# A change to a kernel

A Trainium2 kernel in raw Bass. Each change is traced through the code before it is run; then its result is given, and at the end why.

## The inputs

From the reference program:

~~~python
D_MODEL = 1024
BATCH = 1
SEQ = 1024
DEPTH = 1
GRID_W = 64
N_MIXERS = 3
HEAD_DIM = 64
D_FF = 4 * D_MODEL
D_PLE = 256
NA_HEADS = D_MODEL // HEAD_DIM
NA_KH_MAX = 8
NA_KW = 16
GQA_HEADS = D_MODEL // HEAD_DIM
GQA_KV_HEADS = GQA_HEADS // 4
GQA_GROUP = GQA_HEADS // GQA_KV_HEADS
Q_BLOCK = 128
ROPE_THETA = 10000.0
ML_HEADS = 8
ML_DV = D_MODEL // ML_HEADS
ML_DQK = ML_DV // 2
ML_CHUNK = 64
N_A = (DEPTH + N_MIXERS - 1) // N_MIXERS
N_B = (DEPTH + N_MIXERS - 2) // N_MIXERS
N_C = DEPTH // N_MIXERS
DN_ALPHA = (2 * DEPTH) ** 0.25
DN_BETA = (8 * DEPTH) ** -0.25
EPS = 1e-6
kernel_name = 'hybrid_natten_gqa_mlstm_encoder'
~~~

The reference program's inputs, by name, type and shape:

~~~text
x: float32 [1, 1024, 1024]
p: float32 [1, 1, 1024, 256]
na_w_qkv: float32 [1, 1024, 3072]
na_rpb: float32 [1, 16, 15, 31]
na_w_o: float32 [1, 1024, 1024]
gq_w_qkv: float32 [0, 1024, 1536]
gq_q_norm: float32 [0, 64]
gq_k_norm: float32 [0, 64]
gq_w_o: float32 [0, 1024, 1024]
ml_w_in: float32 [0, 1024, 3104]
ml_b_gates: float32 [0, 32]
ml_norm_g: float32 [0, 1024]
ml_w_o: float32 [0, 1024, 1024]
ln1_g: float32 [1, 1024]
ln1_b: float32 [1, 1024]
w_ff1: float32 [1, 1024, 4096]
w_ff2: float32 [1, 4096, 1024]
ln2_g: float32 [1, 1024]
ln2_b: float32 [1, 1024]
w_ple_gate: float32 [1, 1024, 1024]
w_ple_proj: float32 [1, 256, 1024]
~~~

## The kernel

This version passes the check below. Parts that the changes do not touch are left out, as marked.

~~~python
from contextlib import ExitStack
import numpy as np
import concourse.bass as bass
from concourse import mybir
P = 128
D = 1024
T = 1024
HEAD = 64
HEADS = D // HEAD
PAIRS = HEADS // 2
GRID_W = 64
ROWS = T // GRID_W
KH, KW = 8, 16
GC = 8
GROUPS = T // P
KC = D // P
HALF = 512
DR, DC = 2 * KH - 1, 2 * KW - 1
NB = 3 * P
FF = 4 * D
# ... lines 21 to 27 left out
ACT = mybir.ActivationFunctionType
V_, K_, Q_ = range(3)
W_COLUMN = {V_: 2 * D, K_: D, Q_: 0}
PASSES = ((0, 0), (0, 1), (1, 0))
UNITS = 2 * GROUPS
STEPS = UNITS + 4
GROUP_MMS = KC * len(PASSES)
# ... lines 35 to 52 stand in the diff
    out = []
    for d in blocks_of(g):
        if out and (g + d) % 4:
            out[-1][1] += 1
        else:
            out.append([d, 1])
    return out
def pv_units_at(s):
    out = []
    for h in range(2):
        for k in range(GROUPS):
            if s == GROUPS * h + min(k + 1, GROUPS - 1) + 4:
                out.append((h, k))
# ... lines 66 to 70 left out
def build_program(nc, x, p, w_qkv, rpb, w_o, ln1_g, ln1_b, w_ff1, w_ff2, ln2_g, ln2_b, w_gate, w_proj, mask, out):
    with ExitStack() as ctx:
        S = Shared()
        S.raw = ctx.enter_context(nc.sbuf_tensor("weight_raw", [P, 4, D], F32))
        S.ident = ctx.enter_context(nc.sbuf_tensor("identity", [P, P], F32))
        S.act = [ctx.enter_context(nc.sbuf_tensor(f"act_T_{n}", [P, KC, T], F32R)) for n in ("hi", "lo")]
        S.ps = [ctx.enter_context(nc.psum_tensor(f"bank{i}", [P, HALF], F32)) for i in range(8)]
        S.oT = nc.dram_tensor("attention_T", [PAIRS, P, T], F32).ap()
        S.rpb_rows = nc.dram_tensor("rpb_rows", [GC, HEADS, DR, 3 * GC], F32).ap()
        S.rpb_stored = ctx.enter_context(nc.semaphore("rpb_rows_stored"))
        S.raw_in, S.wo_in, S.ff_in = ([ctx.enter_context(nc.semaphore(f"{n}_raw_in{i}")) for i in range(4)]
                                      for n in ("qkv", "w_o", "mlp"))
        S.x1 = nc.dram_tensor("x_after_attention", [GROUPS, P, D], F32).ap()
# ... lines 84 to 91 left out
def transpose_input(nc, S, x, w_qkv, rpb):
    with ExitStack() as ctx:
        xin = ctx.enter_context(nc.sbuf_tensor("x_tokens", [P, GROUPS, D], F32))
# ... lines 95 to 97 left out
        turned = ctx.enter_context(nc.semaphore("x_turned"))
# ... lines 99 to 111 left out
        def _(pool):
            for c in range(GC):
                src = bass.AP(rpb.tensor, rpb.offset + KW - 1 - GC - c, [[DC, HEADS * DR], [1, 3 * GC]])
                pool.dma_start(S.rpb_rows[c].rearrange("h r w -> (h r) w"), src).then_inc(S.rpb_stored, 16)
# ... lines 116 to 120 left out
        def _(pe):
            pe.wait_ge(ident_ready, 1)
            for n, (g, q) in enumerate(tiles):
# ... lines 124 to 126 left out
                for i in range(4):
                    k = 4 * q + i
                    last = nc.tensor.transpose(S.ps[n % 8][:, i * P:(i + 1) * P], xin[:, g, k * P:(k + 1) * P],
                                               S.ident[:, :])
                last.then_inc(turned, 1)
# ... lines 132 to 136 left out
        def _(act):
            for n, (g, q) in enumerate(tiles):
                act.wait_ge(turned, n + 1)
                nc.scalar.activation(dest(0, g, q), tile(n), ACT.Copy).then_inc(hi_done, 1)
        @block.vector
        def _(dve):
            for n, (g, q) in enumerate(tiles):
                dve.wait_ge(hi_done, n + 1)
                nc.vector.tensor_tensor(dest(1, g, q), tile(n), dest(0, g, q).bitcast(F32),
                                        ALU.subtract).then_inc(lo_done, 1)
# ... lines 147 to 149 left out
def attention(nc, S, w_qkv, mask, w_o):
    with ExitStack() as ctx:
        def sb(name, shape, dt=F32):
            return ctx.enter_context(nc.sbuf_tensor(name, shape, dt))
        def sem(name):
            return ctx.enter_context(nc.semaphore(name))
        w = [sb(f"w_{n}", [P, 2, KC, P], F32R) for n in ("hi", "lo")]
        q_st = sb("q_hi_lo", [P, 2, 2, T], F32R)
        k_st = [sb(f"k_{n}_twice", [P, 2, 2, T], F32R) for n in ("hi", "lo")]
        v_T = sb("v_T", [P, T])
        v_cat = sb("v_hi_lo", [P, 2, GROUPS, 2, 2, HEAD], F32R)
# ... lines 161 to 168 left out
        spare = sb("spare", [P, 1])
        prob = sb("probabilities", [P, 4, NB])
        pT = [sb(f"prob_T_{n}", [P, 4, NB], F32R) for n in ("hi", "lo")]
        o_low = sb("out_low_part", [P, 2, HALF])
        o_st = sb("out_T", [P, T])
        w_hi = sem("w_hi_done")
        w_lo = sem("w_lo_done")
# ... lines 176 to 182 stand in the diff
        bias_ready = sem("bias_ready")
        score_full = sem("score_full")
        score_done = sem("score_done")
# ... lines 186 to 191 stand in the diff
        pv_done = sem("pv_done")
        low_done = sem("out_low_done")
        out_done = sem("out_done")
# ... lines 195 to 201 stand in the diff
            base = buf[:, slot, (1 - first) * P:(2 - first) * P]
            return bass.AP(base.tensor, base.offset, [list(base.ap[0]), [NB - P, count], [1, P]])
        def pairs_loop(eng, body):
            with eng.Fori(0, PAIRS // 2 - 1) as it:
                for par in range(2):
                    body(2 * it + par, par, True, True)
            body(PAIRS - 2, 0, True, False)
            body(PAIRS - 1, 1, False, False)
        @block.sync
        def _(sp):
# ... lines 212 to 216 left out
            def load_bias(h, offset, built):
                built = value(built)
                for qr in range(ROWS):
# ... lines 220 to 223 left out
                    src = bass.AP(S.rpb_rows.tensor, start, [[HEADS * DR * 3 * GC, GC], [1, KH * 3 * GC]])
                    sp.dma_start(bias_in[qr * GC:(qr + 1) * GC, h, r0:r0 + KH, :].rearrange("p r w -> p (r w)"), src)\
# ... lines 226 to 239 left out
            def body(j, par, more, loads):
                if loads:
                    column = value(j * P + 2 * P)
                    for kind in range(3):
                        split = value(3 * j + (3 + kind + 1))
                        sp.wait_ge(w_hi, split)
                        sp.wait_ge(w_lo, split)
# ... lines 247 to 258 left out
        def _(pool):
            nc.gpsimd.memset(bias_in[:, :, :, :], MASKED).then_inc(bias_reset, 1)
            pool.wait_ge(mask_loaded, 16)
            def split(slot, kind, count):
                pool.wait_ge(w_hi, count)
                nc.gpsimd.tensor_tensor(w[1][:, slot, :, :], S.raw[:, kind, :].rearrange("p (k n) -> p k n", k=KC),
                                        w[0][:, slot, :, :].bitcast(F32), ALU.subtract).then_inc(w_lo, 1)
            def build_bias(h, loads):
                pool.wait_ge(bias_loaded[h], loads)
                src = bias_in[:, h, :, :].rearrange("p r (d c) -> p d r c", d=3)
                shape = dict(d=3, r=ROWS)
                nc.gpsimd.tensor_tensor(bias_inner[:, h, :].rearrange("p (d r c) -> p d r c", **shape), src,
                                        col_mask[:, :].rearrange("p (d r c) -> p d r c", **shape), ALU.add)
                nc.gpsimd.tensor_copy(bias_full[:, h, :].rearrange("p (d r c) -> p d r c", **shape), src)\
                    .then_inc(bias_ready, 1)
            split(0, V_, 1)
            split(1, K_, 2)
            for h in range(2):
                build_bias(h, 16 * ROWS)
            split(0, Q_, 3)
            split(1, V_, 4)
            def body(j, par, more, loads):
                if more:
                    split((par + 1 + K_) % 2, K_, 3 * j + (3 + K_ + 1))
                    split((par + 1 + Q_) % 2, Q_, 3 * j + (3 + Q_ + 1))
                    pool.wait_ge(score_done, UNITS * j + (GROUPS + 2))
                    build_bias(0, 16 * ROWS * j + 2 * 16 * ROWS)
                if loads:
                    split(par % 2, V_, 3 * j + (6 + V_ + 1))
                if more:
                    pool.wait_ge(score_done, UNITS * j + (UNITS + 2))
# ... lines 290 to 292 left out
        def _(act):
            def split(slot, kind, loads):
                act.wait_ge(S.raw_in[kind], loads)
                nc.scalar.activation(w[0][:, slot, :, :], S.raw[:, kind, :].rearrange("p (k n) -> p k n", k=KC),
                                     ACT.Copy).then_inc(w_hi, 1)
            def evac(par, jn, gi):
                kind, t = gi // 2, gi % 2
                if kind == V_:
                    return
                act.wait_ge(proj_full, 6 * jn + (gi + 1))
                dst = q_st if kind == Q_ else k_st[0]
                for h in range(2):
# ... lines 305 to 325 stand in the diff
                n = P * len(blocks_of(g))
                act.wait_ge(score_done, UNITS * j + (u + 1 + 2))
                nc.scalar.activation(prob[:, u % 4, 0:n], score[:, u % 2, 0:n], ACT.Exp, scale=-1.0,
                                     bias=nmax[:, u % 4:u % 4 + 1],
                                     accum_out=total[:, u % 4:u % 4 + 1]).then_inc(exp_done, 1)
            def out_low(j, h, b):
                act.wait_ge(pv_done, UNITS * j + (GROUPS * h + (5 if b == 0 else 8) + 3))
                act.wait_ge(out_done, 4 * j + (2 * h + b + 1))
                nc.scalar.activation(o_low[0:HEAD, b, :], out_ps[b][HEAD:P, :], ACT.Copy).then_inc(low_done, 1)
            act.sem_inc(exp_done, 2)
            split(0, V_, 16)
            split(1, K_, 16)
# ... lines 338 to 344 stand in the diff
            for gi in (4, 5):
# ... lines 346 to 368 stand in the diff
            def evac(par, jn, gi):
                kind, t = gi // 2, gi % 2
                cols = slice(t * HALF, (t + 1) * HALF)
                src = proj_ps[gi % 2]
                if kind == V_:
                    dve.wait_ge(proj_full, 6 * jn + (gi + 1))
                    nc.vector.tensor_copy(v_T[:, cols], src[:, :]).then_inc(proj_free, 1)
                    return
                dve.wait_ge(proj_hi, 8 * jn + (2 * (gi - 2) + 2))
                low, high = slice(0, HEAD), slice(HEAD, P)
                if kind == Q_:
                    for own, other, h in ((low, high, 0), (high, low, 1)):
                        last = nc.vector.scalar_tensor_tensor(
                            out=q_st[other, par, h, cols], in0=src[own, :], scalar=Q_SCALE,
                            in1=q_st[own, par, h, cols].bitcast(F32), op0=ALU.mult, op1=ALU.subtract)
                    last.then_inc(proj_free, 1)
                    return
# ... lines 386 to 413 stand in the diff
                h, g = u // GROUPS, u % GROUPS
                n = P * len(blocks_of(g))
                table = bias_inner[:, h, :]
                if g == 0:
                    dve.wait_ge(bias_ready, 2 * j + (h + 1 + 2))
                    table = bias_full[:, h, P:NB]
                elif g == GROUPS - 1:
                    table = bias_full[:, h, 0:2 * P]
                dve.wait_ge(score_full, UNITS * j + (u + 1))
                if u:
                    sum_reciprocal(j, u - 1)
                else:
                    dve.wait_ge(exp_done, UNITS * j + (u + 1))
# ... lines 427 to 430 left out
            def sum_reciprocal(j, u):
                dve.wait_ge(exp_done, UNITS * j + (u + 1 + 2))
                nc.vector.reciprocal(recip[:, u % 4:u % 4 + 1], total[:, u % 4:u % 4 + 1]).then_inc(recip_done, 1)
            def normalise(j, u):
                n = P * len(blocks_of(u % GROUPS))
                dve.wait_ge(recip_done, UNITS * j + (u + 1))
                nc.vector.tensor_scalar(prob[:, u % 4, 0:n], prob[:, u % 4, 0:n], recip[:, u % 4:u % 4 + 1], None,
                                        ALU.mult).then_inc(prob_ready, 1)
            def out_sum(j, h, b):
                if h == 0 and b == 0:
                    dve.wait_ge(out_stored, 16 * j + 16)
                dve.wait_ge(low_done, 4 * j + (2 * h + b + 1))
                nc.vector.tensor_tensor(o_st[HEAD * h:HEAD * (h + 1), b * HALF:(b + 1) * HALF],
                                        out_ps[b][0:HEAD, :], o_low[0:HEAD, b, :], ALU.add).then_inc(out_done, 1)
            for credit, n in ((proj_free, 2), (score_done, 2), (turned_lo, 2), (out_done, 2)):
                dve.sem_inc(credit, n)
# ... lines 447 to 469 stand in the diff
            def project(par, jn, first, last):
                for m in range(first, last):
                    gi, i = divmod(m, GROUP_MMS)
                    kind, t = gi // 2, gi % 2
                    k, (wp, ap) = i // len(PASSES), PASSES[i % len(PASSES)]
                    if i == 0:
# ... lines 476 to 498 stand in the diff
                h, g = u // GROUPS, u % GROUPS
                keys = blocks_of(g)
# ... lines 501 to 517 stand in the diff
                queries = [q for q in (k - 1, k, k + 1) if 0 <= q < GROUPS]
                for b in range(2):
                    mine = [q for q in queries if q // 4 == b]
                    if not mine:
                        continue
                    for part in range(2):
                        at = mine[0] - (k - 1)
                        mm = nc.tensor.matmul(
                            out_ps[b][:, (mine[0] - 4 * b) * P:(mine[-1] + 1 - 4 * b) * P],
                            v_cat[:, par, k, h, :, :].rearrange("p a d -> p (a d)"),
                            pT[part][:, k % 4, at * P:(at + len(mine)) * P],
                            start=(part == 0 and k == (0 if b == 0 else 3)),
                            stop=(part == 1 and k == (4 if b == 0 else 7)), skip_group_check=True)
                mm.then_inc(pv_done, 1)
# ... lines 532 to 538 stand in the diff
                    if more and s < FILL_STEPS:
# ... lines 540 to 549 stand in the diff
    src = bass.AP(a.tensor, a.offset + row * width + column, [[width, P], [P * width, rows], [1, cols]])
    return sp.dma_start(S.raw[:, slot, :].rearrange("p (k n) -> p k n", k=rows), src)
def broadcast_row(a):
    return bass.AP(a.tensor, a.offset, [[0, P], [1, D]])
LN_STEPS = 6
def layer_norm_start(nc, dve, row, stats, mv, chain, at):
    for h in range(2):
        nc.vector.bn_stats(stats[:, h, :], row[:, h * HALF:(h + 1) * HALF]).then_inc(chain, 1)
    dve.wait_ge(chain, at + 2)
    nc.vector.memset(mv[:, 5:6], 0.0)
    nc.vector.bn_aggr(mv[:, 0:2], stats[:, :, :]).then_inc(chain, 1)
    dve.wait_ge(chain, at + 3)
    nc.vector.tensor_scalar_add(mv[:, 2:3], mv[:, 1:2], EPS).then_inc(chain, 1)
def layer_norm_finish(nc, dve, row, mv, gain, chain, at):
    nc.vector.reciprocal(mv[:, 4:5], mv[:, 3:4]).then_inc(chain, 1)
    dve.wait_ge(chain, at + 5)
    nc.vector.tensor_scalar(row, row, mv[:, 0:1], mv[:, 4:5], ALU.subtract, ALU.mult).then_inc(chain, 1)
    dve.wait_ge(chain, at + 6)
    return nc.vector.tensor_tensor(row, row, gain, ALU.mult)
def output_projection(nc, S, x, w_o, ln_g, ln_b, p, w_proj):
    with ExitStack() as ctx:
        def sb(name, shape, dt=F32):
            return ctx.enter_context(nc.sbuf_tensor(name, shape, dt))
        def sem(name):
            return ctx.enter_context(nc.semaphore(name))
# ... lines 575 to 595 left out
        turned = sem("x1_turned")
        turned_hi = sem("x1_T_hi_done")
        turned_lo = sem("x1_T_lo_done")
# ... lines 599 to 608 left out
        def _(sp):
            def value(v):
                return in_register(sp, v)
            def load(t, par):
                place, split, read = value(t * P), value(t + 1), value(2 * t + 2)
                place_x = value(t * (GC * D))
                sp.wait_ge(o_lo, split)
# ... lines 616 to 640 left out
        def _(pool):
            pool.sem_inc(o_lo, 2)
            def split(t, par):
                pool.wait_ge(o_hi, t + 1)
                nc.gpsimd.tensor_tensor(o_part[1][:, par, :, :], o_raw[:, par, :, :],
                                        o_part[0][:, par, :, :].bitcast(F32), ALU.subtract).then_inc(o_lo, 1)
            split(0, 0)
            pool.wait_ge(ln_in, 32)
            def body(t, par, nth):
                if not (isinstance(t, int) and t == GROUPS - 1):
                    split(t + 1, 1 - par)
# ... lines 652 to 655 left out
        def _(act):
            def split(t, par, nth):
                act.wait_ge(o_in[par], 16 * nth + 16)
                act.wait_ge(y_full, 2 * t + 2)
                nc.scalar.activation(o_part[0][:, par, :, :], o_raw[:, par, :, :], ACT.Copy).then_inc(o_hi, 1)
            def turned_tile(t, par):
                for q in range(2):
                    act.wait_ge(turned, 2 * t + (q + 1))
                    nc.scalar.activation(S.act[0][:, 4 * q:4 * q + 4, bass.ds(t * P, P)], x1_T_tile(par, q),
                                         ACT.Copy).then_inc(turned_hi, 1)
            split(0, 0, 0)
            for n in range(KC):
                act.wait_ge(S.wo_in[n % 4], 16 * (n // 4 + 1))
                nc.scalar.activation(wo[0][:, n, :], S.raw[:, n % 4, :], ACT.Copy).then_inc(wo_hi, 1)
            def body(t, par, nth):
                if not (isinstance(t, int) and t == GROUPS - 1):
                    split(t + 1, 1 - par, nth + par)
                act.wait_ge(chain, LN_STEPS * t + 4)
                nc.scalar.activation(mv[:, par, 3:4], mv[:, par, 2:3], ACT.Sqrt).then_inc(deviation, 1)
                if not (isinstance(t, int) and t == 0):
                    turned_tile(t - 1, 1 - par)
                if isinstance(t, int) and t == GROUPS - 1:
                    turned_tile(t, par)
            tiles_loop(act, body)
        @block.vector
        def _(dve):
            for credit, n in ((y_free, 4), (turned_lo, 4)):
                dve.sem_inc(credit, n)
            for n in range(KC):
                dve.wait_ge(wo_hi, n + 1)
                nc.vector.tensor_tensor(wo[1][:, n, :], S.raw[:, n % 4, :], wo[0][:, n, :].bitcast(F32),
                                        ALU.subtract).then_inc(wo_lo, 1)
            dve.wait_ge(ln_in, 32)
            def body(t, par, nth):
# ... lines 690 to 692 left out
                for h in range(2):
                    cols = slice(h * HALF, (h + 1) * HALF)
                    dve.wait_ge(y_full, 2 * t + (h + 1 + 4))
                    nc.vector.scalar_tensor_tensor(out=row[:, cols], in0=xin[:, par, cols], scalar=ALPHA,
                                                   in1=S.ps[2 * par + h][:, :], op0=ALU.mult, op1=ALU.add)\
# ... lines 698 to 702 left out
                if not (isinstance(t, int) and t == 0):
                    turned_tile(t - 1, 1 - par)
                if isinstance(t, int) and t == GROUPS - 1:
                    turned_tile(t, par)
            def turned_tile(t, par):
                for q in range(2):
                    dve.wait_ge(turned_hi, 2 * t + (q + 1))
                    nc.vector.tensor_tensor(S.act[1][:, 4 * q:4 * q + 4, bass.ds(t * P, P)], x1_T_tile(par, q),
                                            S.act[0][:, 4 * q:4 * q + 4, bass.ds(t * P, P)].bitcast(F32),
                                            ALU.subtract).then_inc(turned_lo, 1)
            tiles_loop(dve, body)
        @block.tensor
        def _(pe):
            pe.sem_inc(y_full, 4)
            def turn(t, par):
                pe.wait_ge(x1_ready, t + 1)
                for q in range(2):
                    pe.wait_ge(turned_lo, 2 * t + (q + 1))
                    for i in range(4):
                        k = 4 * q + i
                        mm = nc.tensor.transpose(S.ps[4 + 2 * par + q][:, i * P:(i + 1) * P],
                                                 x1[:, par, k * P:(k + 1) * P], S.ident[:, :])
                    mm.then_inc(turned, 1)
            def body(t, par, nth):
                first = isinstance(t, int) and t == 0
# ... lines 728 to 730 left out
                for k in range(KC):
                    if first:
                        pe.wait_ge(wo_lo, k + 1)
                    for h in range(2):
                        for n, (wp, ap) in enumerate(PASSES):
                            mm = nc.tensor.matmul(S.ps[2 * par + h][:, :], o_part[ap][:, par, k, :],
                                                  wo[wp][:, k, h * HALF:(h + 1) * HALF],
                                                  start=(k == 0 and n == 0), stop=(k == KC - 1 and n == 2))
                        if k == KC - 1:
                            mm.then_inc(y_full, 1)
                if not first:
# ... lines 742 to 745 left out
BLOCK_CHUNKS = 4
# ... lines 747 to 754 left out
def mlp(nc, S, p, w_ff1, w_ff2, ln_g, ln_b, w_gate, w_proj, out):
    with ExitStack() as ctx:
        def sb(name, shape, dt=F32):
            return ctx.enter_context(nc.sbuf_tensor(name, shape, dt))
        def sem(name):
            return ctx.enter_context(nc.semaphore(name))
# ... lines 761 to 764 left out
        gated = sb("gated", [P, 2, HALF])
        relu = sb("relu", [P, 2, HALF])
# ... lines 767 to 780 left out
        relu_done = sem("relu_done")
        square = sem("square_done")
# ... lines 783 to 794 left out
        GROUPS1 = 2 * BLOCK_CHUNKS
# ... lines 796 to 801 left out
        def _(sp):
            def value(v):
                return in_register(sp, v)
            def load_gate(half, i):
                load_rows(sp, S, i, w_gate, 2 * i * P, 2, HALF, half * HALF).then_inc(S.ff_in[i], 16)
            def load_ff1(c, column):
                src = bass.AP(w_ff1.tensor, column, [[FF, P], [P * FF, KC], [1, P]])
                sp.dma_start(S.raw[:, c, :].rearrange("p (k n) -> p k n", k=KC), src).then_inc(S.ff_in[c], 16)
# ... lines 810 to 823 left out
            def body(b, last):
                row = value(b * (BLOCK_CHUNKS * P * D))
                for c in range(BLOCK_CHUNKS):
                    place = value(row + c * P * D)
                    split = value(8 * b + (c + 4 + 7))
                    sp.wait_ge(w_lo, split)
                    sp.dma_start(S.raw[:, c, :], bass.AP(w_ff2.tensor, place, [[D, P], [1, D]]))\
                      .then_inc(S.ff_in[c], 16)
                if last:
# ... lines 833 to 836 left out
                for c in range(BLOCK_CHUNKS):
                    place = value(b * (BLOCK_CHUNKS * P) + (BLOCK_CHUNKS + c) * P)
                    split = value(8 * b + (8 + c + 7))
                    sp.wait_ge(w_lo, split)
# ... lines 841 to 856 left out
        def _(pool):
            def low(dst, hi, slot, count):
                pool.wait_ge(w_hi, count)
                nc.gpsimd.tensor_tensor(dst, S.raw[:, slot, :], hi.bitcast(F32), ALU.subtract).then_inc(w_lo, 1)
            for m in range(PC + 8):
                low(target(1, m), target(0, m), m % 2 if m < PC else (m - PC) % 4, m + 1)
            for c in range(2):
                low(block_target(1, 6 + c), block_target(0, 6 + c), c, W_BLOCK + c + 1)
            def body(b, last):
                for i in range(GROUPS1 + 1):
# ... lines 867 to 876 stand in the diff
                pool.wait_ge(scaled, t + 1)
                nc.gpsimd.tensor_tensor(y[:, t, :], y[:, t, :], S.raw[:, 1, :], ALU.add).then_inc(out_ready, 1)
        @block.scalar
        def _(act):
            def high(dst, slot, loads):
                act.wait_ge(S.ff_in[slot], loads)
                nc.scalar.activation(dst, S.raw[:, slot, :], ACT.Copy).then_inc(w_hi, 1)
            P_LOADS = (16, 16, 64, 64)
            for m in range(PC):
                high(target(0, m), m, 16)
            for n in range(4):
                act.wait_ge(p_turned, n + 1)
                nc.scalar.activation(hid[0][:, n % 2, (n // 2) * HALF:(n // 2 + 1) * HALF], S.ps[4 + n][:, :],
                                     ACT.Copy).then_inc(p_hi, 1)
            for i in range(4):
                high(target(0, PC + i), i, P_LOADS[i] + 16)
# ... lines 893 to 899 left out
            for i in range(4):
                if i < 3:
                    act.wait_ge(wg_used, i + 1)
                high(target(0, PC + 4 + i), i, P_LOADS[i] + 32)
            for c in range(2):
                high(block_target(0, 6 + c), c, P_LOADS[c] + 48)
            sigmoids(1)
            def body(b, last):
                for i in range(GROUPS1 + 1):
                    for s, after in enumerate(SPLIT_AFTER):
                        if after == i and not (last and s >= 6):
                            kind, c = IN_BLOCK[s]
                            if kind == "ff1" and s >= 6:
                                act.wait_ge(ff1_full, GROUPS1 * b + (4 + 2 * (c - 2) + 2))
                            loads = {0: 4, 1: 5}[0 if kind == "ff1" else 1] + (2 if c >= 4 else 0)
                            slot = c % 4
                            high(block_target(0, s), slot, 32 * b + (P_LOADS[slot] + 16 * (loads - 1)))
                    if i < GROUPS1:
                        act.wait_ge(ff1_full, GROUPS1 * b + (i + 1 + 4))
                        act.wait_ge(hid_lo, GROUPS1 * b + (i + 1 + 2))
                        nc.scalar.activation(relu[:, i % 2, :], S.ps[i % 4][:, :], ACT.Relu).then_inc(relu_done, 1)
                        act.wait_ge(square, GROUPS1 * b + (i + 1))
                        nc.scalar.activation(hid[0][:, i // 2, (i % 2) * HALF:(i % 2 + 1) * HALF], relu[:, i % 2, :],
                                             ACT.Copy).then_inc(hid_hi, 1)
# ... lines 924 to 928 left out
        def _(dve):
            for credit, n in ((gate_done, 2), (hid_lo, 4), (y_added, 4)):
                dve.sem_inc(credit, n)
            for n in range(4):
                dve.wait_ge(p_hi, n + 1)
                cols = slice((n // 2) * HALF, (n // 2 + 1) * HALF)
                nc.vector.tensor_tensor(hid[1][:, n % 2, cols], S.ps[4 + n][:, :], hid[0][:, n % 2, cols].bitcast(F32),
                                        ALU.subtract).then_inc(p_lo, 1)
            for u in range(2 * GROUPS):
                half, t = divmod(u, GROUPS)
                cols = slice(half * HALF, (half + 1) * HALF)
                dve.wait_ge(sigmoid, u + 1)
                dve.wait_ge(ple_full, u + 1)
                nc.vector.tensor_tensor(gated[:, u % 2, :], gated[:, u % 2, :], S.ps[2 + u % 2][:, :], ALU.mult)\
                    .then_inc(product, 1)
                dve.wait_ge(y_in[t], 16)
                dve.wait_ge(product, u + 1)
                nc.vector.scalar_tensor_tensor(out=y[:, t, cols], in0=y[:, t, cols], scalar=ALPHA,
                                               in1=gated[:, u % 2, :], op0=ALU.mult, op1=ALU.add)\
# ... lines 948 to 953 stand in the diff
                                            hid[0][:, i // 2, cols].bitcast(F32), ALU.subtract).then_inc(hid_lo, 1)
                for n in range(TILES2):
                    t, h = divmod(n, 2)
                    cols = slice(h * HALF, (h + 1) * HALF)
                    dve.wait_ge(ff2_full, TILES2 * b + (n + 1))
                    nc.vector.tensor_tensor(y[:, t, cols], y[:, t, cols], S.ps[4 + n % 4][:, :], ALU.add)\
                        .then_inc(y_added, 1)
                    if last and h == 1:
# ... lines 962 to 970 left out
        def _(pe):
            pe.sem_inc(ff1_full, 4)
            for n in range(4):
                c, th = n % 2, n // 2
                pe.wait_ge(S.ff_in[2 + th], 64)
                for i in range(4):
                    mm = nc.tensor.transpose(S.ps[4 + n][:, i * P:(i + 1) * P],
                                             S.raw[:, 2 + th, i * PLE + c * P:i * PLE + (c + 1) * P], S.ident[:, :])
                mm.then_inc(p_turned, 1)
            def gate_columns(part, k):
                return wb[part][:, k // 2, (k % 2) * HALF:(k % 2 + 1) * HALF]
            for u in range(2 * GROUPS):
                half, t = divmod(u, GROUPS)
                tokens = slice(t * P, (t + 1) * P)
                pe.wait_ge(gate_done, u + 1)
                for k in range(KC):
                    if t == 0 and k % 2 == 0:
                        pe.wait_ge(w_lo, PC + 4 * half + k // 2 + 1)
                    for n, (wp, ap) in enumerate(PASSES):
                        mm = nc.tensor.matmul(S.ps[u % 2][:, :], S.act[ap][:, k, tokens], gate_columns(wp, k),
                                              start=(k == 0 and n == 0), stop=(k == KC - 1 and n == 2))
                    if u == GROUPS - 1 and k % 2 and k < KC - 1:
                        mm.then_inc(wg_used, 1)
                mm.then_inc(gate_full, 1)
                if u == 0:
                    pe.wait_ge(p_lo, 4)
                for k in range(PC):
                    for n, (wp, ap) in enumerate(PASSES):
                        mm = nc.tensor.matmul(S.ps[2 + u % 2][:, :], hid[ap][:, k, tokens],
                                              hid[wp][:, PC + k, half * HALF:(half + 1) * HALF],
                                              start=(k == 0 and n == 0), stop=(k == PC - 1 and n == 2))
                mm.then_inc(ple_full, 1)
            pe.wait_ge(gate_done, 2 * GROUPS + 2)
            def body(b, last):
                for i in range(GROUPS1):
# ... lines 1006 to 1008 left out
                    pe.wait_ge(hid_lo, GROUPS1 * b + (i + 1))
                    for k in range(KC):
                        for n, (wp, ap) in enumerate(PASSES):
                            mm = nc.tensor.matmul(S.ps[i % 4][:, :], w1[wp][:, c % 2, k, :],
                                                  S.act[ap][:, k, th * HALF:(th + 1) * HALF],
                                                  start=(k == 0 and n == 0), stop=(k == KC - 1 and n == 2))
                    mm.then_inc(ff1_full, 1)
                for n in range(TILES2):
# ... lines 1017 to 1019 left out
                    if n in (0, TILES2 // 2):
                        pe.wait_ge(hid_lo, GROUPS1 * b + (GROUPS1 - 1 + (n > 0) + 4))
                    pe.wait_ge(y_added, TILES2 * b + (n + 1))
                    for k in range(BLOCK_CHUNKS):
                        for i, (wp, ap) in enumerate(PASSES):
                            mm = nc.tensor.matmul(S.ps[4 + n % 4][:, :], hid[ap][:, k, t * P:(t + 1) * P],
                                                  wb[wp][:, k, h * HALF:(h + 1) * HALF],
                                                  start=(k == 0 and i == 0), stop=(k == BLOCK_CHUNKS - 1 and i == 2))
                    mm.then_inc(ff2_full, 1)
# ... lines 1029 to 1036 left out
def kernel(**inputs):
# ... lines 1038 to 1042 left out
    args = [nc.dram_tensor(name, a.shape, mybir.dt.from_np(a.dtype), kind="ExternalInput").ap()
            for name, a in arrays.items()]
    shape = inputs["x"].shape
    args.append(nc.dram_tensor("out", shape, F32, kind="ExternalOutput").ap())
# ... lines 1047 to 1049 left out
~~~

## The check

Each version is built for the chip and then run in the instruction-level simulator with its race detector on. The run must end, and the outputs must be finite and agree with the reference within bounds. A version can fail by a data race, a semaphore race, a deadlock, NaN or inf, wrong values, a read of memory that it has not written, or a refusal by the build. The simulator fills memory that was never written with NaN and refuses most reads of bytes that still belong to an earlier tile.

## Change 1, to the kernel above

~~~diff
--- before.py
+++ after.py
@@ -35,18 +35,7 @@
 FILL = 6 * GROUP_MMS
 FILL_STEPS = STEPS - 1
 EVAC_STEP = [(GROUP_MMS * (gi + 1) - 1) * FILL_STEPS // FILL + 1 for gi in range(6)]
-V_TILE_STEP = (6, 9)
-def transposed_tiles(with_v):
-    out = []
-    for s in range(STEPS):
-        if 2 <= s < UNITS + 2:
-            out.append((s, "P", s - 2))
-        if with_v and s in V_TILE_STEP:
-            out.append((s, "V", V_TILE_STEP.index(s)))
-    return out
-N_TILES = len(transposed_tiles(True))
-def tiles_at(step, with_v):
-    return [(n, kind, i) for n, (s, kind, i) in enumerate(transposed_tiles(with_v)) if s == step]
+V_TURN_STEP = (5, 8)
 def blocks_of(g):
     return [d for d in (-1, 0, 1) if 0 <= g + d < GROUPS]
 def runs_of(g):
@@ -176,7 +165,8 @@
         proj_full = sem("proj_full")
         proj_free = sem("proj_free")
         proj_hi = sem("proj_hi_done")
-        k_ready = sem("k_ready")
+        k_hi_twice = sem("k_hi_twice")
+        k_lo_once = sem("k_lo_once")
         bias_loaded = [sem(f"bias_loaded{h}") for h in range(2)]
         mask_loaded = sem("mask_loaded")
         bias_reset = sem("bias_reset")
@@ -186,6 +176,9 @@
         exp_done = sem("exp_done")
         recip_done = sem("recip_done")
         prob_ready = sem("prob_ready")
+        v_turned = sem("v_turned")
+        v_hi = sem("v_hi_done")
+        v_lo = sem("v_lo_done")
         turned = sem("tile_turned")
         turned_hi = sem("tile_hi_done")
         turned_lo = sem("tile_lo_done")
@@ -195,7 +188,6 @@
         out_stored = sem("out_stored")
         block = ctx.enter_context(nc.Block())
         proj_ps, score_ps, tile_ps, out_ps = S.ps[0:2], S.ps[2:4], S.ps[4:6], S.ps[6:8]
-        PRE_TILES = 2
         Q_SCALE = HEAD ** -0.5
         def pT_part(buf, g, first, count):
             slot = (g + first) % 4
@@ -305,21 +297,25 @@
                     rows = slice(HEAD * h, HEAD * (h + 1))
                     nc.scalar.activation(dst[rows, par, h, t * HALF:(t + 1) * HALF], proj_ps[gi % 2][rows, :],
                                          ACT.Copy, scale=Q_SCALE if kind == Q_ else 1.0).then_inc(proj_hi, 1)
-            def turned_tile(par, j, n, kind, index):
-                src = tile_ps[n % 2]
-                act.wait_ge(turned, N_TILES * j + (PRE_TILES + n + 1))
-                if kind == "V":
-                    last = nc.scalar.activation(
-                        v_cat[:, par, 4 * index:4 * index + 4, :, 0, :],
-                        src[:, :].rearrange("p (g h d) -> p g h d", g=4, h=2), ACT.Copy)
-                else:
-                    g = index % GROUPS
-                    act.wait_ge(pv_done, UNITS * j + (index + 1))
-                    for first, count in runs_of(g):
-                        at = first - blocks_of(g)[0]
-                        last = nc.scalar.activation(pT_part(pT[0], g, first, count),
-                                                    src[:, at * P:(at + count) * P].rearrange(
-                                                        "p (b q) -> p b q", b=count), ACT.Copy)
+                if kind == K_:
+                    for h in range(2):
+                        own, other = slice(HEAD * h, HEAD * (h + 1)), slice(HEAD * (1 - h), HEAD * (2 - h))
+                        nc.scalar.activation(dst[other, par, h, t * HALF:(t + 1) * HALF], proj_ps[gi % 2][own, :],
+                                             ACT.Copy).then_inc(k_hi_twice, 1)
+            def turned_v(par, jn, t):
+                act.wait_ge(v_turned, 2 * jn + (t + 1))
+                nc.scalar.activation(v_cat[:, par, 4 * t:4 * t + 4, :, 0, :],
+                                     proj_ps[t][:, :].rearrange("p (g h d) -> p g h d", g=4, h=2),
+                                     ACT.Copy).then_inc(v_hi, 1)
+            def turned_tile(j, u):
+                g = u % GROUPS
+                act.wait_ge(turned, UNITS * j + (u + 1))
+                act.wait_ge(pv_done, UNITS * j + (u + 1))
+                for first, count in runs_of(g):
+                    at = first - blocks_of(g)[0]
+                    last = nc.scalar.activation(pT_part(pT[0], g, first, count),
+                                                tile_ps[u % 2][:, at * P:(at + count) * P].rearrange(
+                                                    "p (b q) -> p b q", b=count), ACT.Copy)
                 last.then_inc(turned_hi, 1)
             def softmax_exp(j, u):
                 g = u % GROUPS
@@ -338,7 +334,7 @@
             act.wait_ge(proj_full, 2)
             split(0, Q_, 16)
             for t in range(2):
-                turned_tile(0, -1, N_TILES - PRE_TILES + t, "V", t)
+                turned_v(0, 0, t)
             for gi in (2, 3):
                 evac(0, 0, gi)
             split(1, V_, 32)
@@ -346,23 +342,26 @@
                 evac(0, 0, gi)
             def body(j, par, more, loads):
                 for s in range(STEPS + 1):
-                    if more:
-                        if s in EVAC_STEP:
-                            evac(1 - par, j + 1, EVAC_STEP.index(s))
-                        if s == 2:
-                            split((par + 1 + K_) % 2, K_, 16 * j + 32)
-                        if s == EVAC_STEP[1]:
-                            act.wait_ge(proj_full, 6 * j + (6 + 2))
-                            split((par + 1 + Q_) % 2, Q_, 16 * j + 32)
-                        if loads and s == EVAC_STEP[3] + 1:
-                            act.wait_ge(proj_full, 6 * j + (6 + 4))
-                            split(par % 2, V_, 16 * j + 48)
                     if s < UNITS:
                         softmax_exp(j, s)
-                    for n, kind, index in tiles_at(s - 1, more):
-                        turned_tile(1 - par, j, n, kind, index)
+                    if 3 <= s < UNITS + 3:
+                        turned_tile(j, s - 3)
                     for h, b in out_evac_at(s):
                         out_low(j, h, b)
+                    if not more:
+                        continue
+                    if s in EVAC_STEP:
+                        evac(1 - par, j + 1, EVAC_STEP.index(s))
+                    if s - 1 in V_TURN_STEP:
+                        turned_v(1 - par, j + 1, V_TURN_STEP.index(s - 1))
+                    if s == 2:
+                        split((par + 1 + K_) % 2, K_, 16 * j + 32)
+                    if s == EVAC_STEP[1]:
+                        act.wait_ge(proj_full, 6 * j + (6 + 2))
+                        split((par + 1 + Q_) % 2, Q_, 16 * j + 32)
+                    if loads and s == EVAC_STEP[3] + 1:
+                        act.wait_ge(proj_full, 6 * j + (6 + 4))
+                        split(par % 2, V_, 16 * j + 48)
             pairs_loop(act, body)
         @block.vector
         def _(dve):
@@ -386,28 +385,26 @@
                 for own, h in ((low, 0), (high, 1)):
                     last = nc.vector.tensor_tensor(k_st[1][own, par, h, cols], src[own, :],
                                                    k_st[0][own, par, h, cols].bitcast(F32), ALU.subtract)
-                last.then_inc(proj_free, 1)
-                for own, other, h in ((low, high, 0), (high, low, 1)):
-                    nc.vector.tensor_copy(k_st[0][other, par, h, cols], k_st[0][own, par, h, cols].bitcast(F32))
-                dve.wait_ge(proj_free, 6 * jn + (gi + 1 + 2))
+                last.then_inc(k_lo_once, 1)
+                dve.wait_ge(k_hi_twice, 4 * jn + (2 * t + 2))
+                dve.wait_ge(k_lo_once, 2 * jn + (t + 1))
                 for own, other, h in ((low, high, 0), (high, low, 1)):
                     last = nc.vector.tensor_copy(k_st[1][other, par, h, cols],
                                                  k_st[1][own, par, h, cols].bitcast(F32))
-                last.then_inc(k_ready, 1)
-            def turned_tile(par, j, n, kind, index):
-                src = tile_ps[n % 2]
-                dve.wait_ge(turned_hi, N_TILES * j + (PRE_TILES + n + 1))
-                if kind == "V":
-                    dst = v_cat[:, par, 4 * index:4 * index + 4, :, :, :]
-                    nc.vector.tensor_tensor(dst[:, :, :, 1, :], src[:, :].rearrange("p (g h d) -> p g h d", g=4, h=2),
-                                            dst[:, :, :, 0, :].bitcast(F32), ALU.subtract).then_inc(turned_lo, 1)
-                    return
-                g = index % GROUPS
+                last.then_inc(proj_free, 1)
+            def turned_v(par, jn, t):
+                dve.wait_ge(v_hi, 2 * jn + (t + 1))
+                dst = v_cat[:, par, 4 * t:4 * t + 4, :, :, :]
+                nc.vector.tensor_tensor(dst[:, :, :, 1, :], proj_ps[t][:, :].rearrange("p (g h d) -> p g h d", g=4, h=2),
+                                        dst[:, :, :, 0, :].bitcast(F32), ALU.subtract).then_inc(v_lo, 1)
+            def turned_tile(j, u):
+                dve.wait_ge(turned_hi, UNITS * j + (u + 1))
+                g = u % GROUPS
                 for first, count in runs_of(g):
                     at = first - blocks_of(g)[0]
                     last = nc.vector.tensor_tensor(
                         pT_part(pT[1], g, first, count),
-                        src[:, at * P:(at + count) * P].rearrange("p (b q) -> p b q", b=count),
+                        tile_ps[u % 2][:, at * P:(at + count) * P].rearrange("p (b q) -> p b q", b=count),
                         pT_part(pT[0], g, first, count).bitcast(F32), ALU.subtract)
                 last.then_inc(turned_lo, 1)
             def add_bias(j, u):
@@ -447,23 +444,25 @@
             for gi in (0, 1):
                 evac(0, 0, gi)
             for t in range(2):
-                turned_tile(0, -1, N_TILES - PRE_TILES + t, "V", t)
+                turned_v(0, 0, t)
             for gi in range(2, 6):
                 evac(0, 0, gi)
             def body(j, par, more, loads):
                 for s in range(STEPS + 1):
-                    if more and s in EVAC_STEP:
-                        evac(1 - par, j + 1, EVAC_STEP.index(s))
                     if s < UNITS:
                         add_bias(j, s)
                     if s == UNITS:
                         sum_reciprocal(j, s - 1)
                     if 1 <= s <= UNITS:
                         normalise(j, s - 1)
-                    for n, kind, index in tiles_at(s - 1, more):
-                        turned_tile(1 - par, j, n, kind, index)
+                    if 3 <= s < UNITS + 3:
+                        turned_tile(j, s - 3)
                     for h, b in out_evac_at(s):
                         out_sum(j, h, b)
+                    if more and s in EVAC_STEP:
+                        evac(1 - par, j + 1, EVAC_STEP.index(s))
+                    if more and s - 1 in V_TURN_STEP:
+                        turned_v(1 - par, j + 1, V_TURN_STEP.index(s - 1))
             pairs_loop(dve, body)
         @block.tensor
         def _(pe):
@@ -476,23 +475,24 @@
                         if t == 0:
                             pe.wait_ge(w_lo, 3 * jn + (kind + 1))
                         pe.wait_ge(proj_free, 6 * jn + (gi + 1))
+                        if kind == K_:
+                            pe.wait_ge(v_lo, 2 * jn + (t + 1))
                     mm = nc.tensor.matmul(proj_ps[gi % 2][:, :], w[wp][:, (par + kind) % 2, k, :],
                                           S.act[ap][:, k, t * HALF:(t + 1) * HALF],
                                           start=(i == 0), stop=(i == GROUP_MMS - 1))
                     if i == GROUP_MMS - 1:
                         mm.then_inc(proj_full, 1)
-            def turn_v(j, n, t):
-                pe.wait_ge(proj_free, 6 * j + (6 + t + 1 + 2))
-                pe.wait_ge(turned_lo, N_TILES * j + (PRE_TILES + n + 1))
+            def turn_v(jn, t):
+                pe.wait_ge(proj_free, 6 * jn + (t + 1 + 2))
                 for i in range(4):
-                    mm = nc.tensor.transpose(tile_ps[n % 2][:, i * P:(i + 1) * P],
+                    mm = nc.tensor.transpose(proj_ps[t][:, i * P:(i + 1) * P],
                                              v_T[:, t * HALF + i * P:t * HALF + (i + 1) * P], S.ident[:, :])
-                mm.then_inc(turned, 1)
-            def turn_p(j, n, u):
+                mm.then_inc(v_turned, 1)
+            def turn_p(j, u):
                 pe.wait_ge(prob_ready, UNITS * j + (u + 1))
-                pe.wait_ge(turned_lo, N_TILES * j + (PRE_TILES + n + 1))
+                pe.wait_ge(turned_lo, UNITS * j + (u + 1))
                 for i in range(len(blocks_of(u % GROUPS))):
-                    mm = nc.tensor.transpose(tile_ps[n % 2][:, i * P:(i + 1) * P],
+                    mm = nc.tensor.transpose(tile_ps[u % 2][:, i * P:(i + 1) * P],
                                              prob[:, u % 4, i * P:(i + 1) * P], S.ident[:, :])
                 mm.then_inc(turned, 1)
             def scores(par, j, u):
@@ -501,17 +501,17 @@
                 cols = slice((g + keys[0]) * P, (g + keys[-1] + 1) * P)
                 if u == 0:
                     pe.wait_ge(proj_free, 6 * j + (6 + 2))
-                    pe.wait_ge(k_ready, 2 * j + 2)
                 pe.wait_ge(score_done, UNITS * j + (u + 1))
                 for part in range(2):
                     mm = nc.tensor.matmul(score_ps[u % 2][:, 0:P * len(keys)], q_st[:, par, h, g * P:(g + 1) * P],
                                           k_st[part][:, par, h, cols], start=(part == 0), stop=(part == 1))
                 mm.then_inc(score_full, 1)
-            def weigh_v(par, j, h, k, more):
+            def weigh_v(par, j, h, k):
                 u = GROUPS * h + min(k + 1, GROUPS - 1)
-                n = tiles_at(u + 2, more)[0][0]
-                pe.wait_ge(turned_lo, N_TILES * j + (PRE_TILES + n + 1 + 2))
+                pe.wait_ge(turned_lo, UNITS * j + (u + 1 + 2))
                 if k == 0:
+                    if h == 0:
+                        pe.wait_ge(v_lo, 2 * j + 2)
                     pe.wait_ge(out_done, 4 * j + (2 * h + 1))
                 if k == 3:
                     pe.wait_ge(out_done, 4 * j + (2 * h + 2))
@@ -532,7 +532,7 @@
             pe.sem_inc(pv_done, 3)
             project(0, 0, 0, 2 * GROUP_MMS)
             for t in range(2):
-                turn_v(-1, N_TILES - PRE_TILES + t, t)
+                turn_v(0, t)
             project(0, 0, 2 * GROUP_MMS, FILL)
             def body(j, par, more, loads):
                 for s in range(STEPS):
@@ -540,10 +540,12 @@
                         project(1 - par, j + 1, FILL * s // FILL_STEPS, FILL * (s + 1) // FILL_STEPS)
                     if s < UNITS:
                         scores(par, j, s)
-                    for n, kind, index in tiles_at(s, more):
-                        (turn_p if kind == "P" else turn_v)(j, n, index)
+                    if 2 <= s < UNITS + 2:
+                        turn_p(j, s - 2)
+                    if more and s in V_TURN_STEP:
+                        turn_v(j + 1, V_TURN_STEP.index(s))
                     for h, k in pv_units_at(s):
-                        weigh_v(par, j, h, k, more)
+                        weigh_v(par, j, h, k)
             pairs_loop(pe, body)
 def load_rows(sp, S, slot, a, row, rows=1, cols=D, column=0):
     width = a.shape[-1]
@@ -867,10 +869,6 @@
                     for s, after in enumerate(SPLIT_AFTER):
                         if after == i and not (last and s >= 6):
                             low(block_target(1, s), block_target(0, s), IN_BLOCK[s][1] % 4, 8 * b + (W_BLOCK + 2 + s + 1))
-                    if i < GROUPS1:
-                        pool.wait_ge(relu_done, GROUPS1 * b + (i + 1))
-                        nc.gpsimd.tensor_tensor(relu[:, i % 2, :], relu[:, i % 2, :], relu[:, i % 2, :], ALU.mult)\
-                            .then_inc(square, 1)
             blocks_loop(pool, body)
             pool.wait_ge(ln_in, 32)
             for t in range(GROUPS):
@@ -948,6 +946,9 @@
                     .then_inc(gate_done, 1)
             def body(b, last):
                 for i in range(GROUPS1):
+                    dve.wait_ge(relu_done, GROUPS1 * b + (i + 1))
+                    nc.vector.tensor_tensor(relu[:, i % 2, :], relu[:, i % 2, :], relu[:, i % 2, :], ALU.mult)\
+                        .then_inc(square, 1)
                     dve.wait_ge(hid_hi, GROUPS1 * b + (i + 1))
                     cols = slice((i % 2) * HALF, (i % 2 + 1) * HALF)
                     nc.vector.tensor_tensor(hid[1][:, i // 2, cols], relu[:, i % 2, :],
~~~

### Trace

1. The hunks in order.
- Constants: `tiles_at` and `N_TILES` go; `V_TURN_STEP = (5, 8)` arrives.
- Semaphores: `k_ready` goes; `k_hi_twice`, `k_lo_once`, `v_turned`, `v_hi`, `v_lo` arrive; `PRE_TILES` goes.
- ScalarE: K evacuation also writes the other half of `k_st[0]`. V tiles are read from `proj_ps[t]` (banks 0 and 1) into `v_cat`. P tiles use `tile_ps[u % 2]` (banks 4 and 5). The evacuations move to the end of a step.
- VectorE: K evacuation copies only the low part; `proj_free` comes after that copy. `turned_v` increments `v_lo`. The evacuations move to the end of a step.
- TensorE: `project` for K waits on `v_lo`; `turn_v` transposes into `proj_ps[t]`; `turn_p` and `weigh_v` count by unit.
- MLP: squaring `relu` moves from GpSimd to VectorE.

2. Numbers: `UNITS` = 16, `STEPS` = 20, `FILL_STEPS` = 19, `GROUP_MMS` = 8·3 = 24, `FILL` = 144. `EVAC_STEP[gi]` = (24(gi+1)−1)·19//144 + 1 gives 4, 7, 10, 13, 16, 19. TensorE at step s projects m from 144s//19 up to 144(s+1)//19: s=3 gives 22..29, s=5 gives 37..44, s=6 gives 45..52, s=9 gives 68..74.

3. Prelude. TensorE projects gi 0 and 1, then `turn_v(0, t)` waits `proj_free` ≥ 3 and 4, which is the credit of 2 plus the two V copies. VectorE runs `evac` 0 and 1 and then `turned_v`. ScalarE runs `turned_v(0, 0, t)` after `proj_full` ≥ 2. `v_lo` reaches 1 and 2, so K groups gi=2 and gi=3 start on `pe.wait_ge(v_lo, 2 * jn + (t + 1))`. Each of these engines arrives without needing a later one, so the prelude makes progress.

4. Prelude, K evacuation. VectorE waits `proj_hi` ≥ 2, then subtracts out of `proj_ps[0]`, while ScalarE goes on to read the same bank for the `k_hi_twice` copies. Are these two reads ordered? No printed wait orders them; `dve.wait_ge(k_hi_twice, ...)` stands after the subtract. Both only read the bank. The Trainium skill, on its PSUM page, says a ScalarE read with a VectorE read on one bank and quadrant also collides on the chip. Whether the check's detector reports two reads is not shown, so this stays a possible fault. Bytes in SBUF are kept apart: ScalarE writes the other half of `k_st[0]`, VectorE reads its own half.

5. Reuse of the K banks. `proj_free` for K is incremented by the last low copy, after the wait on `k_hi_twice`, so both ScalarE readers are done. `scores` at u=0 waits `proj_free` ≥ 6j+8, which counts all six groups and covers both halves of K in `k_st`. Removing `k_ready` is closed by that wait.

6. Loop, j=0, first steps. gi=0 ends at m=23, in TensorE step 3. VectorE evacuates it at the end of its step 4, making `proj_free` 2+6+1 = 9. `turn_v(1, 0)` at TensorE step 5 waits 6+0+1+2 = 9. VectorE step 4 needs only `scores` 4, issued in TensorE step 4, so this closes.

7. Loop, j=0, TensorE step 6. Question: can `v_lo` arrive in time? The body calls `project(1 - par, j + 1, ...)` first and `scores(par, j, s)` after it. m runs 45..52; at m=48, gi=2, i=0, kind is K and t is 0, so the queue waits `v_lo` ≥ 2·1+1 = 3. The prelude left 2, and the credit list (`proj_free`, `score_done`, `turned_lo`, `out_done`) gives `v_lo` nothing. The third increment is `turned_v(1 - par, j + 1, 0)` on VectorE, called when `s - 1 in V_TURN_STEP`, which is s=6, at the end of that step.

8. VectorE at s=6 begins with `add_bias(j, 6)`, which does `dve.wait_ge(score_full, UNITS * j + (u + 1))`, here 7. `score_full` is incremented once per `scores` call, and the printed start of the TensorE block and its line before the prelude (`pe.sem_inc(pv_done, 3)`) add no credit to it. After steps 0 to 5 it is 6. The seventh comes from `scores(par, 0, 6)`, which stands behind the blocked `project` on the same queue.

9. Could ScalarE or a reorder break the circle? ScalarE at s=6 starts with `softmax_exp(j, 6)`, waiting `score_done` ≥ 6+1+2 = 9, from VectorE's `add_bias` of unit 6. Its own `turned_v`, which gives `v_hi`, is also later in step 6, so it is stuck as well. TensorE only pulls weight loads ahead; matmuls stay in program order, by the Trainium skill's TensorE page. No engine can reach the missing increment, whatever the timing.

10. Does the loop reach step 6 intact? At step 5 `turn_p(3)` needs `prob_ready` 4 (VectorE s=4) and `turned_lo` 4 (credit 2 plus units 0 and 1, at s=3 and s=4). `weigh_v` h=0, k=0 needs `turned_lo` 1+1+2 = 4 and `v_lo` 2. ScalarE's `turned_tile` for units 0 to 2 needs `pv_done` up to 3, the credit. All are met, so the three engines arrive at the circle. The same pattern would stand at step 9, where m=72 waits `v_lo` ≥ 4 and VectorE's `turned_v` follows `add_bias(j, 9)`.

11. MLP square on VectorE: it waits `relu_done`, increments `square`, and the later read of `relu` follows `hid_hi`, which ScalarE gives only after waiting `square`. The SBUF operands are legal on VectorE, and the order closes.

12. Weighing. The circle in steps 7 to 9 is certain on every schedule: TensorE waits `v_lo`, VectorE waits `score_full`, ScalarE waits `score_done`. The overlapping reads of step 4 come earlier in time but involve no write, and a report of them is only possible. The forecast is a hang in the first pair at step 6.

Verdict before the run: it deadlocks (chance of passing: 3 in 100).

### Result

The version failed with a data race.

~~~text
PsumBankConflict: PSUM bank conflict (core 0): DVE READ(bank0) and the earlier Activation READ(bank0) both use PSUM bank 0, partitions 0-31, and nothing orders them: the earlier instruction is Activation instruction #24 and engine DVE is only synchronized with Activation instructions through #23.
Prior Instruction I-775 : ACT Activation out=[dt.float32r@k_hi_twice_set+262144:[[4096, 64], [1, 512]]] in=[dt.float32@bank0_set:[[512, 64], [1, 512]], 0, 1, 0] func=ActivationFunctionType.Copy  update:S[k_hi_twice]++1
Current Instruction I-1433 : DVE TensorTensor wait:S[proj_hi_done]>=2 out=[dt.float32r@k_lo_twice_set:[[4096, 64], [1, 512]]] in=[dt.float32@bank0_set:[[512, 64], [1, 512]], dt.float32@k_hi_twice_set:[[4096, 64], [1, 512]]] op=AluOpType.subtract 
~~~

## Trying a fix

Step 4 found it: Activation #24 is the first `k_hi_twice` copy, I-775; I-1433 subtracts from bank0 knowing only #23, through `proj_hi_done` >= 2. The `k_hi_twice` wait must precede the subtract. Steps 7 to 9 hold too, so `V_TURN_STEP` moves one step earlier.

~~~diff
--- before.py
+++ after.py
@@ -36,5 +36,5 @@
 FILL_STEPS = STEPS - 1
 EVAC_STEP = [(GROUP_MMS * (gi + 1) - 1) * FILL_STEPS // FILL + 1 for gi in range(6)]
-V_TURN_STEP = (5, 8)
+V_TURN_STEP = (4, 7)
 def blocks_of(g):
     return [d for d in (-1, 0, 1) if 0 <= g + d < GROUPS]
@@ -383,9 +383,9 @@
                     last.then_inc(proj_free, 1)
                     return
+                dve.wait_ge(k_hi_twice, 4 * jn + (2 * t + 2))
                 for own, h in ((low, 0), (high, 1)):
                     last = nc.vector.tensor_tensor(k_st[1][own, par, h, cols], src[own, :],
                                                    k_st[0][own, par, h, cols].bitcast(F32), ALU.subtract)
                 last.then_inc(k_lo_once, 1)
-                dve.wait_ge(k_hi_twice, 4 * jn + (2 * t + 2))
                 dve.wait_ge(k_lo_once, 2 * jn + (t + 1))
                 for own, other, h in ((low, high, 0), (high, low, 1)):
~~~

All four ScalarE reads of a K bank now end before VectorE reads it, and ScalarE waits on nothing from that subtract. `v_lo` 3 and 4 now come at the ends of VectorE steps 5 and 8, before TensorE steps 6 and 9 ask. The new risk is `turn_v` at steps 4 and 7 waiting for the V copy at the end of the same VectorE step; those steps need only scores already issued. Left-out lines remain a smaller risk. Chance of passing: 82 in 100.

The patched version passed the check.

The run confirms that both edits together pass; neither hunk was run alone, and the patched version was not run on a chip. By the code it cures both faults and gives up the overlap of the subtract with ScalarE's second copies. The forecast's "need only scores already issued" is false: VectorE step 4 also needs `turned_hi` 2 and step 7 needs `turned_hi` 5. ScalarE gives these in its own steps 4 and 7, after `turned` and `pv_done`; the counts it needs there are the starting credit or come from earlier TensorE steps, so the waits still close.

## Why change 1 failed

The deciding rule is in the message (`READ` against `READ` on one bank) and in the Trainium skill's PSUM page, which counts reads against reads as collisions per bank and quadrant. Before the change ScalarE read the K bank only for `proj_hi`, and VectorE made the second high copy from `k_st[0]` in SBUF.

For the circle the rule is queue order: an increment that a queue waits for must not stand behind a wait that the same queue has still to satisfy. Before the change V was turned in `tile_ps`, and `project` had no wait on the low part of V.

A chip would be harmed where the reads overlap: that page reports `PSUM_COLLISION` and wrong data for such a pair.

The trace in hindsight. Step 4 found the exact pair and then let it go: "Whether the check's detector reports two reads is not shown, so this stays a possible fault." Step 12 ranked it below the hang because the reads "involve no write". Yet the PSUM page cited in step 4 includes reads, and the result reports this conflict between two reads as a data race. With no wait between the pair, the missing order holds on every schedule, and it lies in the prelude, before the loop's step 6.

Step 6 reaches a true conclusion on a false ground: VectorE step 4 does not need "only `scores` 4", since `turned_tile(j, 1)` also waits `turned_hi` 2. That wait rests on `turn_p` of unit 1 in TensorE step 3, so it closes too.

The circle of steps 7 to 9 recounts correctly: m=48 lies in 45..52, `v_lo` is 2 where 3 is needed, and `scores` 6 stands behind it. It is a second fault by the code, but no run showed it alone, since the race stopped the version first. The patched version does not have it: with `V_TURN_STEP = (4, 7)`, VectorE's `turned_v` comes at the end of step 5, ahead of `add_bias(j, 6)`.

To carry over. When a change gives ScalarE a further read of a PSUM bank after the increment that releases VectorE, check that VectorE's wait covers that read too: two unordered accesses by different engines to one bank and quadrant are a fault even when both are reads, and one in the prelude is met before a hang in the loop.
